# A change to a kernel

A Trainium2 kernel in raw Bass. Each change is traced through the code before it is run; then its result is given, and at the end why.

## The inputs

From the reference program:

~~~python
D_MODEL = 1024
BATCH = 1
SEQ = 512
DEPTH = 1
EPS = 1e-6
A_GROUPS = 8
A_GROUP_DIM = D_MODEL // A_GROUPS
A_WIDTH = A_GROUPS * A_GROUP_DIM
CHUNK = 128
B_HEADS = 8
B_HEAD_DIM = D_MODEL // 16
B_V_DIM = 2 * B_HEAD_DIM
QK_WIDTH = B_HEADS * 2 * B_HEAD_DIM
B_WIDTH = B_HEADS * B_V_DIM
Q_BLOCK = 128
IN_COLS = 2 * A_WIDTH + 2 * QK_WIDTH + B_WIDTH
N_GROUPS = 4
EXPERTS_PER_GROUP = 8
N_EXPERTS = N_GROUPS * EXPERTS_PER_GROUP
TOP_K = 2
D_EXPERT = D_MODEL // 4
MOE_BLOCK = 128
MEM_LEN = 256
HEAD_DIM = 64
NSA_HEADS = 8
NSA_GROUPS = 2
NSA_HPG = NSA_HEADS // NSA_GROUPS
NSA_WIDTH = NSA_HEADS * HEAD_DIM
KV_WIDTH = NSA_GROUPS * HEAD_DIM
CMP_BLOCK = 32
CMP_STRIDE = 16
CMP_HIDDEN = 256
SLC_BLOCK = 64
SLC_TOPK = 16
WINDOW = 512
NSA_Q_BLOCK = 64
FORCE = 1e6
CONV_WIDTH = 512
CONV_KSIZE = 31
MEM_HEADS = 4
MEM_HEAD_DIM = 128
MEM_WIDTH = MEM_HEADS * MEM_HEAD_DIM
N_BRANCH = 3
D_FF = -(-8 * D_MODEL // (3 * 256)) * 256
RMS_EPS = 1e-6
LN_EPS = 1e-5
def setup_inputs(seed=0):
    out = dict(first_inputs(seed))
    for name, value in second_inputs(seed + 1).items():
        if name != "x":
            out[name + "_2"] = value
    return out
def setup_inputs(seed=0):
    import zlib
    import numpy as np
    out = dict(_drawn_inputs(seed))
    spreads = {}
    factors = {'v_norm_g': 3.743,
     'b_s': 2.961,
     'q_norm_g': 4.238,
     'k_norm_g': 2.86,
     'lambda_k1': 5.195,
     'lambda_q2': 5.584,
     'sub_norm_g': 3.944,
     'b_gate': 3.786,
     'b_rg': 5.837,
     'b_re': 4.757,
     'norm_mix_2': 8.0,
     'nsa_qk_norm_2': 8.0,
     'cmp_pos_2': 46.296,
     'conv_b_2': 47.61,
     'conv_ln_g_2': 40.009,
     'conv_ln_b_2': 198.599,
     'norm_mem_2': 8.0,
     'mem_qk_norm_2': 8.0,
     'norm_ffn_2': 14.405}
    for name, (base, spread) in spreads.items():
        noise = np.random.default_rng([zlib.crc32(name.encode()), seed]).standard_normal(out[name].shape)
        drawn = base * np.exp(spread * noise) if base else spread * noise
        out[name] = __import__('jax').numpy.asarray(drawn.astype(out[name].dtype))
    for name, factor in factors.items():
        out[name] = (out[name] * factor).astype(out[name].dtype)
    return out
~~~

## The kernel

This version passes the check below. Parts that the changes do not touch are left out, as marked.

~~~python
from contextlib import ExitStack
import numpy as np
import concourse.bass as bass
from concourse import mybir
ALU = mybir.AluOpType
ACT = mybir.ActivationFunctionType
F32 = mybir.dt.float32
AX = mybir.AxisListType.X
P = 128
D = 1024
T = 512
KD = D // P
NT = T // P
HEADS1 = 8
EXPERTS, GROUPS, EPG, DFE = 32, 4, 8, 256
# ... lines 16 to 30 left out
RS = 4
R32 = mybir.dt.float32r
CPE = 3 * FE
PAIRS = EPG // 2
SLOTS = 64
# ... lines 36 to 47 left out
MOE0, MOE1 = C0["moe"], C0["moe"] + EXPERTS * CPE
CMP0, CMP1 = C0["cmp"], C0["cmp"] + 8
# ... lines 50 to 55 left out
def split_no(c):
    return c if c < MOE0 else c - (MOE1 - MOE0) - (CMP1 - CMP0 if c >= CMP1 else 0)
# ... lines 58 to 90 left out
def block_program(nc, xT, memT, stream, small, rows, outT, cT_dram, x_dram, gates_dram, tok_dram):
    with ExitStack() as ctx:
# ... lines 93 to 96 left out
        psum = ctx.enter_context(nc.psum_tensor("psum", [P, 8, 512], F32))
        area_at = -(-nc.sbuf_base // 32) * 32
# ... lines 99 to 103 left out
        high_at = -(-nc.sbuf_base // 32) * 32
# ... lines 105 to 136 left out
        weights_used = sem("weights_used")
# ... lines 138 to 141 left out
        def tile(i, n=512):
            return area[:, i, 0:n]
# ... lines 144 to 151 left out
        X = 0
        VA = K
        HF, HG, CBT = 48, 8, 24
        SQ1, XG, XT, LS = 48, 32, 16, 56
        HH, HL, Q2, QM, KSW, KM, VM, VSW, UP, CV, ON = 8, 16, 24, 28, 32, 34, 36, 38, 40, 4, 0
# ... lines 157 to 162 left out
        def rounded(name, first, shape):
            return nc.alloc_sbuf_tensor_at(name, shape, R32, offset=area_at + 2048 * first)
        xt = area[:, XT:XT + 8, :].rearrange("p (t a) b -> p t (a b)", t=NT)
        rows_in = area[:, 24:32, :].rearrange("p (q a) b -> p q (a b)", q=PAIRS)
# ... lines 167 to 176 stand in the diff
        rsl = [area[:, 58, 8 + PAIRS * x:8 + PAIRS * x + PAIRS] for x in range(2)]
        WCOL = EPG + 2
        cbx = row[:, 384:384 + NT * GROUPS * WCOL].rearrange("p (i g n) -> p i g n", i=NT, g=GROUPS)
        idx = nc.alloc_sbuf_tensor_at("idx", [P, 2 * PAIRS], mybir.dt.uint32, offset=area_at + 2048 * 58 + 64)
        posm = row[:, 0:160].rearrange("p (i e) -> p i e", i=NT)
        slot = row[:, 160:224]
        before = row[:, 256:384]
        flag = sb("flag", [1, 8])
        flag_i = ctx.enter_context(nc.sbuf_tensor("flag_i", [1, 8], mybir.dt.int32))
        st = {}
        for part in ("sq", "sum", "root", "out"):
            st["norm" + part] = sem(f"norm_{part}")
# ... lines 189 to 194 left out
        S = lambda name: st[name]
        HB = {"qk": 0, "kv": 16, "q2": 18, "km": 26}
        NB = {"n1": 0, "nx": 1, "nm": 2, "nf": 3}
# ... lines 198 to 313 left out
        def _(pool):
# ... lines 315 to 350 left out
            def split(lo, hi):
                turns = (hi - lo) // 12
                with pool.Fori(0, turns) as t:
                    for j in range(12):
                        low(t * 12 + (split_no(lo) + j + 1), lo + j)
                for c in range(lo + 12 * turns, hi):
                    low(split_no(c) + 1, c)
            def low(count, c):
                pool.wait_ge(w_hi, count)
                for n in (slice(0, 512), slice(512, CH)):
                    ins = nc.gpsimd.tensor_tensor(ring_lo[:, c % RS, n], ring[:, c % R, n],
                                                  ring_hi[:, c % RS, n].bitcast(F32), ALU.subtract)
                ins.then_inc(w_lo, 1)
# ... lines 364 to 370 left out
            for n in range(2 * KD):
                c = C0["gate1"] + RS + n
                low(split_no(c) + 1, c)
                if n % 2:
# ... lines 375 to 377 left out
                    nc.gpsimd.tensor_tensor(tr(YAL + k), tile(U + k), tr(YAH + k).bitcast(F32), ALU.subtract).then_inc(
# ... lines 379 to 386 left out
            nc.gpsimd.iota(slot, pattern=[[1, SLOTS]], base=1, channel_multiplier=0,
                           allow_small_or_imprecise_dtypes=True).then_inc(S("consts2"), 1)
            pool.wait_ge(S("consts2"), 1)
            nc.gpsimd.memset(before, 1.0).then_inc(S("consts2"), 1)
            pool.wait_ge(S("consts2"), 2)
            nc.gpsimd.affine_select(out=before, in_=before, compare_op=ALU.is_gt, fill=0.0, base=0,
                                    pattern=[[1, P]], channel_multiplier=-1).then_inc(S("consts2"), 1)
            nc.gpsimd.iota(cbx[:, :, :, EPG + 1], pattern=[[P, NT], [0, GROUPS]], base=0, channel_multiplier=1,
                           allow_small_or_imprecise_dtypes=True).then_inc(S("consts2"), 1)
# ... lines 396 to 407 left out
            crowded = pool.value_load(flag_i[0:1, 0:1], min_val=0, max_val=1)
            with pool.If(crowded == 1):
# ... lines 410 to 412 left out
                with pool.Fori(0, GROUPS) as g:
                    pool.wait_ge(S("fb_hid"), g * (EPG * FE) + 1)
                    for e in range(EPG):
                        pool.dma_start(tile(CBT + e), cT_dram[bass.ds(g * EPG + e, 1), :].partition_broadcast(
                            P).rearrange("p a n -> p (a n)")).then_inc(S("cb_in"), 16)
# ... lines 418 to 424 stand in the diff
                tap, c = divmod(s, 2)
                c += 2
                src, w = upad[:, c, tap:tap + T], par("convw", c * TAPS + tap)
                if tap == 0:
                    ins = nc.gpsimd.tensor_scalar(tile(CV + c), src, w, par("convb", c), ALU.mult, ALU.add)
                else:
                    term = tile(KVC + s % 2)
                    pool.wait_ge(S("conv_pool"), s - 1)
                    link(nc.gpsimd.tensor_scalar(term, src, w, 0.0, ALU.mult, ALU.add))
                    ins = nc.gpsimd.tensor_tensor(tile(CV + c), tile(CV + c), term, ALU.add)
                ins.then_inc(S("conv_pool"), 1)
            for n in range(3 * KD):
                for s in range(3 * n, min(3 * n + 3, 2 * TAPS)):
                    conv_step(s)
                c = C0["gate2"] + RS + n
                low(split_no(c) + 1, c)
            split(C0["merge2"] + RS, NCHUNK)
        @block.tensor
        def _(pe):
            def wait_chunk(c):
                pe.wait_ge(w_lo, split_no(c) + 1)
            def mm(out, lhsT, rhs, first, last):
                return nc.tensor.matmul(out, lhsT, rhs, start=first, stop=last)
# ... lines 448 to 453 left out
            def by_tile(c, bank, rhs, n=T, off=0, nk=KD, used=True):
# ... lines 455 to 457 left out
                if used:
                    ins.then_inc(weights_used, 1)
                return ins
            def token_sums(sq, k, last):
                for t in range(NT):
                    ins = mm(psum[:, t, 0:1], sq[:, P * t:P * t + P], ones[:, 0:1], k == 0, last)
                return ins
            def spread_rstd(count, bank=7):
                if count == 1:
                    pe.wait_ge(consts, 16)
                wide(4, 6)
                pe.wait_ge(S("rstd_ok"), count)
                for t in range(NT):
                    ins = mm(psum[:, bank, P * t:P * t + P], root[:, 1, t:t + 1].to_broadcast([P, P]), ident[:], True,
                             True)
                ins.then_inc(S("rstd_bc"), 1)
                wide(3, 6)
# ... lines 475 to 477 left out
            def norm_sum(name, sq, n=T, bank=7):
                for k in range(KD):
                    pe.wait_ge(S("normsq"), KD * NB[name] + k + 1)
                    ins = mm(psum[:, bank, 0:n], ones[:], sq(k), k == 0, k == KD - 1)
                ins.then_inc(S("normsum"), 1)
            def token_major(c, banks, lhs, nt, ready):
                for kp in range(4):
# ... lines 485 to 492 left out
                    ins.then_inc(weights_used, 1)
# ... lines 494 to 661 left out
            for m in range(2):
                k = KD - 1
                mm3(psum[:, m, :], parts(C0["out1"] + m, P * k, P * k + P), (tr(MGH + k), tr(MGL + k)), False,
                    True).then_inc(weights_used, 1)
# ... lines 666 to 690 left out
            pe.wait_ge(S("sq_sum"), KD - 2)
# ... lines 692 to 696 left out
            pe.wait_ge(S("consts2"), 4)
# ... lines 698 to 712 left out
            def turn_sel(g, p, bank):
                for i in range(NT):
                    ins = nc.tensor.transpose(psum[:, bank, P * i:P * i + P],
                                              sel[:, i, P * p:P * p + P].bitcast(F32), ident[:])
                ins.then_inc(S("sp_t"), 1)
            def weigh(g, p, bank, at, first=0):
                for i in range(NT):
                    ins = mm(psum[:, bank, at + first:at + WCOL], sel[:, i, P * p:P * p + P].bitcast(F32),
                             cbx[:, i, g, first:WCOL], i == 0, i == NT - 1)
                return ins
# ... lines 723 to 728 stand in the diff
                    return arrived(c, 0)
                def turn_rows(g, p, half):
                    pe.wait_ge(S(f"rows_in{p}"), 16 * (g + 1))
                    if p == 0 and g >= 2:
                        pe.wait_ge(S("sp_x"), 16 * (g - 1) - 1 + half)
# ... lines 734 to 740 left out
                def scatter(g, half, m):
                    if m == 0:
                        pe.wait_ge(S("sp_yl"), PAIRS * g + 2 * half + 2)
                        pe.wait_ge(S("sp_selT"), PAIRS * (g + 1))
                    if half == 0 and m < 2 and g < GROUPS - 1:
                        pe.wait_ge(S("sp_gd" if m else "sp_ga"), PAIRS * (g + 2))
                    elif g or half or m >= 2:
                        pe.wait_ge(S("sp_x"), KD * (2 * g + half) + m - 1)
                    for p in (2 * half, 2 * half + 1):
                        for x, t in enumerate((yt_hi, yt_lo)):
                            ins = mm(psum[:, 5 + m % 2, :], t[:, p, P * m:P * m + P], selT[g % 2][:, p, :],
                                     p % 2 == 0 and x == 0, p % 2 == 1 and x == 1)
                    ins.then_inc(S("sp_s"), 1)
# ... lines 754 to 784 left out
                def unit(g, n):
                    more = g < GROUPS - 1
                    if g == 0 and n < 12:
                        opening(n)
                    elif n < 4:
                        if n == 0 and more:
                            pe.wait_ge(S("sp_sel"), PAIRS * (g + 2))
                            pe.wait_ge(S("sp_selT"), PAIRS * (g + 1))
                            for p in range(PAIRS):
                                ins = weigh(g + 1, p, 7, WCOL * p)
                            ins.then_inc(S("sp_c"), 1)
                        if g:
                            scatter(g - 1, 1, 2 * n)
                            scatter(g - 1, 1, 2 * n + 1)
                    elif n < 8:
                        if more:
                            if n == 4:
                                pe.wait_ge(S("sp_cs"), 2 * (g + 2))
                            else:
                                pe.wait_ge(S("sp_selT"), PAIRS * (g + 1) + n - 4)
                            turn_sel(g + 1, n - 4, 7)
                    elif n < 12:
                        if more:
                            turn_rows(g + 1, n - 8, 0)
                            turn_rows(g + 1, n - 8, 1)
                    elif n < 16:
                        scatter(g, 0, 2 * n - 24)
                        scatter(g, 0, 2 * n - 23)
                def between(g, p, step):
                    if p == 0 and step in (1, 4, 7):
                        unit(g, step // 3)
                    elif p and step in (1, 4, 7, 10):
                        unit(g, 4 * p - 1 + step // 3)
                def first(g, p, kps):
                    for kp in kps:
                        w = [chunk(g, GC["h", p] + 2 * kp + ex) for ex in range(2)]
                        for k in (2 * kp, 2 * kp + 1):
                            if k == 0 or k == 4:
                                pe.wait_ge(S("sp_gd" if k else "sp_ga"), PAIRS * g + p + 1)
                            for ex in range(2):
                                s0 = P * p + SLOTS * ex
                                ins = mm(psum[SLOTS * ex:SLOTS * ex + SLOTS, p % 2, :],
                                         tile(HGS[g % 2] + k)[:, s0:s0 + SLOTS],
                                         w[ex][:, 512 * (k % 2):512 * (k % 2) + 512], k == 0, k == KD - 1)
                                if k == 2 * kp + 1:
                                    ins.then_inc(weights_used, 1)
                            between(g, p, k)
                def turn(g, p):
                    pe.wait_ge(S("sp_hid"), g * PAIRS + p + 1)
                    for f in range(FE):
                        ins = nc.tensor.transpose(psum[:, 2, P * f:P * f + P],
                                                  root[:, 0, 256 * (p % 2) + P * f:256 * (p % 2) + P * f + P],
# ... lines 837 to 853 stand in the diff
                            if p < PAIRS - 1:
                                between(g, p + 1, 8 + 2 * f + half)
# ... lines 856 to 858 left out
                for g in range(GROUPS):
                    first(g, 0, range(4))
                    for p in range(1, PAIRS):
                        first(g, p, (0, 1))
# ... lines 863 to 873 stand in the diff
                pe.wait_ge(S("rt_out"), 2)
                mm(psum[:, 5, :], ones[:], tile(SQ1), True, False)
# ... lines 876 to 881 left out
                with pe.Fori(0, GROUPS) as g:
                    for step, p in SEQ:
                        if step == "h":
                            pe.wait_ge(S("fb_hid"), g * (EPG * FE) + (2 * FE * p + 1))
                            pe.wait_ge(S("fb_add"), g * (PAIRS * KD) + (KD * max(p - 1, 0) + 1))
                            for kp in range(4):
                                for ex in range(2):
# ... lines 889 to 896 left out
                                    ins.then_inc(weights_used, 1)
                        else:
                            pe.wait_ge(S("fb_hid"), g * (EPG * FE) + (2 * FE * min(p + 2, PAIRS) + 1))
                            w2s = {}
                            for m in range(KD):
                                pe.wait_ge(S("fb_add"), g * (PAIRS * KD) + max(KD * p + m - 4 + 2, 1))
                                for x in range(4):
# ... lines 904 to 908 left out
                                             tile(HG + 4 * (p % 2) + FE * ex + f), x == 0, x == 3)
                                    if m == KD - 1:
# ... lines 911 to 916 stand in the diff
                    pe.wait_ge(loads[(MOE0 + i) % R], 16 * landed(c) + turns)
                    return ring[:, (MOE0 + i) % R, :]
                x, half = divmod(i - R, 2)
                pe.wait_ge(S(f"more{x}"), 16 * ((c - MOE0) // RM + 1) + turns)
# ... lines 921 to 935 stand in the diff
                for t in range(NT):
                    for kk in range(4):
                        k = 4 * kp + kk
                        if t == 0:
                            pe.wait_ge(S("normout"), KD * NB["nx"] + k + 1)
                        ins = mm3(psum[:, t, 0:256], tokens(HH, HL)(k, t), parts(c, 256 * kk, 256 * kk + 256),
                                  k == 0, k == KD - 1)
                ins.then_inc(weights_used, 1)
# ... lines 944 to 962 left out
            for kv in range(2):
                pe.wait_ge(S("kv_xp"), 4 * kv + 4)
                for q in range(4):
# ... lines 966 to 973 left out
                    ins.then_inc(weights_used, 1)
# ... lines 975 to 987 left out
            pe.wait_ge(S("normroot"), NB["nm"] + 1)
            normed("q2", q2_entries())
            pe.wait_ge(S("normout"), KD * NB["nm"] + 8)
            normed("km", km_entries(), prior=lambda j: pe.wait_ge(S("hdout"), HB["q2"] + 5 + j))
            for kp in range(4):
# ... lines 993 to 999 left out
                ins.then_inc(weights_used, 1)
            pe.wait_ge(S("hdout"), HB["km"] + 4)
            pe.wait_ge(S("vm_out"), 2)
            def gate2(n, ks):
# ... lines 1004 to 1010 left out
                if KD - 1 in ks:
                    ins.then_inc(weights_used, 1)
# ... lines 1013 to 1134 left out
            token_sums(tile(SCR2), 0, True).then_inc(S("normsum"), 1)
# ... lines 1136 to 1171 left out
        def _(act):
            def A(out, in_, f, bias=0.0, scale=1.0, accum=None):
                if accum is not None:
                    return nc.scalar.activation(out, in_, f, bias=bias, scale=scale, accum_out=accum)
                return nc.scalar.activation(out, in_, f, bias=bias, scale=scale)
            used = [0]
            def high(c):
                act.wait_ge(loads[c % R], 16 * landed(c))
                A(ring_hi[:, c % RS, :], ring[:, c % R, :], ACT.Copy).then_inc(w_hi, 1)
# ... lines 1181 to 1187 left out
            def norm(name, src, sq, n=T, ready=None, bank=7, then=None):
                for k in range(KD):
                    if ready is not None:
                        ready(k)
                    A(sq(k), src(k), ACT.Square).then_inc(S("normsq"), 1)
                if then is not None:
                    then()
                act.wait_ge(S("normsum"), NB[name] + 1)
                if n == T and name != "n2":
                    A(root[:, 1, 0:NT], psum[:, 0:NT, 0], ACT.Sqrt, bias=eps[:, 0:1], scale=1.0 / D).then_inc(
                        S("normroot"), 1)
                    return
                A(root[:, 0, 0:n], psum[:, bank, 0:n], ACT.Sqrt, bias=eps[:, 0:1], scale=1.0 / D).then_inc(
                    S("normroot"), 1)
# ... lines 1202 to 1271 left out
            for hf in range(2):
                follow(C0["vb"] + 4 * hf + 4)
                for t in range(NT):
                    A(vb[:, t, 512 * hf:512 * hf + 512], psum[:, 4 * hf + t, :], ACT.Copy).then_inc(S("v_out"), 1)
# ... lines 1276 to 1278 left out
            def gate1(u):
                if u % 2 == 0 and 2 <= u <= 4 * KD:
                    n = u // 2 - 1
                    act.wait_ge(weights_used, C0["gate1"] + n + 1)
                    if n >= 2:
                        act.wait_ge(S(f"gate_kept{n % 2}"), 16 * (n // 2))
                    A(tile(STAGE1 + n % 2), psum[:, 7, :], ACT.Copy).then_inc(S("gate_raw"), 1)
# ... lines 1286 to 1302 left out
            A(root[0:8, 0, :], psum[0:8, 6, :], ACT.Sqrt, eps[0:8, 0:1], 1.0 / P).then_inc(S("onroot"), 1)
            act.wait_ge(S("gates_in0"), 16 * 2 * KD)
            for j in range(2):
                for m in range(KD):
# ... lines 1307 to 1309 left out
                    if j and m:
                        act.wait_ge(S("merged"), m)
                        act.dma_start(tile(X + m - 1), xT[m - 1]).then_inc(x_in, 16)
            act.wait_ge(S("merged"), KD)
            act.dma_start(tile(X + KD - 1), xT[KD - 1]).then_inc(x_in, 16)
# ... lines 1315 to 1317 left out
            def preload(f, at):
                A(flag[0:1, at:at + 1], eps[0:1, 0:1], f)
            def x1_rows(m):
                act.wait_ge(S("xt_t"), m + 1)
                A(xt[:, :, P * m:P * m + P], psum[:, 4 + m % 2, :].rearrange("p (t n) -> p t n", t=NT),
                  ACT.Copy).then_inc(S("xt_out"), 1)
# ... lines 1324 to 1328 left out
            for m in range(KD - 1):
                after_out1(m)
                A(tile(SQ1 + m), tile(X + m), ACT.Square).then_inc(S("x1_sq"), 1)
                A(tile(XG + m), tile(X + m), ACT.Copy, 0.0, par("norm2", m)).then_inc(S("xg"), 1)
# ... lines 1333 to 1336 left out
            A(tile(SQ1 + KD - 1), tile(X + KD - 1), ACT.Square).then_inc(S("x1_sq"), 1)
            x1_rows(KD - 2)
            act.wait_ge(S("lg_mm"), 1)
            A(rs[:, 8, :], psum[:, 7, 256:260], ACT.Sqrt, eps[:, 0:1], 1.0 / D).then_inc(S("rt_root"), 1)
            x1_rows(KD - 1)
            preload(ACT.Exp, 3)
            act.wait_ge(S("rt_max"), 1)
            A(rt[:, 1, :, 0:GROUPS], rt[:, 1, :, 0:GROUPS], ACT.Exp).then_inc(S("rt_exp"), 1)
            act.wait_ge(S("rt_max"), 2)
            A(rs[:, 5, :], rs[:, 4, :], ACT.Exp).then_inc(S("rt_exp"), 1)
            preload(ACT.Silu, 4)
            def turned_sel(g, p, bank):
                act.wait_ge(S("sp_t"), g * PAIRS + p + 1)
                A(selT[g % 2][:, p, :], psum[:, bank, :], ACT.Copy).then_inc(S("sp_selT"), 1)
            def gathered():
                def rows_even(g, p):
                    act.wait_ge(S("sp_g"), 2 * (g * PAIRS + p) + 1)
                    A(area[:, HGS[g % 2]:HGS[g % 2] + 4, P * p:P * p + P],
                      psum[:, 5, :].rearrange("p (k n) -> p k n", k=4), ACT.Copy).then_inc(S("sp_ga"), 1)
                def silu(g, p):
                    act.wait_ge(weights_used, g * CPG + (C0["moe"] + GC["h", p] + 8))
                    if p == 0:
                        act.wait_ge(S("sp_cs"), 2 * (g + 1))
                    if p >= 2:
# ... lines 1361 to 1367 stand in the diff
                for p in range(PAIRS):
                    rows_even(0, p)
                silu(0, 0)
                for p in range(PAIRS):
# ... lines 1372 to 1390 stand in the diff
                    if more:
                        turned_sel(g + 1, 0, 7)
                    silu(g, 1)
# ... lines 1394 to 1400 stand in the diff
                    silu(g, 2)
# ... lines 1402 to 1413 stand in the diff
                with act.Fori(0, GROUPS) as g:
                    for n in range(EPG):
                        for f in range(FE):
# ... lines 1417 to 1422 stand in the diff
                dense()
# ... lines 1424 to 1433 stand in the diff
            follow(C0["vsw"] + 2)
            for t in range(NT):
                A(vsw[:, t, :], psum[:, t, 0:256], ACT.Copy).then_inc(S("vsw_out"), 1)
# ... lines 1437 to 1441 left out
            for j in range(2):
                follow(C0["kv2"] + 3 + j)
                A(tile(KVC + j), psum[:, 2 + j, :], ACT.Copy).then_inc(S("kv_raw"), 1)
            act.wait_ge(S("kv_raw"), 2)
            for j in range(2):
                src = tile(KVC + j).rearrange("p (n two) -> p two n", two=2)
                for g in range(2):
                    for par_ in range(2):
                        A(x2[64 * par_:64 * par_ + 64, j, g, :], src[64 * g:64 * g + 64, par_, :], ACT.Copy).then_inc(
# ... lines 1451 to 1462 left out
            for g in range(2):
                if g == 0:
                    A(vc[0:NCMP, :, :], psum[0:NCMP, 5, 0:128].rearrange("p (g n) -> p g n", g=2), ACT.Copy).then_inc(
                        S("cmp_out"), 1)
            act.wait_ge(S("cmp_mm"), 2)
            A(root[0:64, 0, 0:2 * NCMP], psum[0:64, 6, 0:2 * NCMP], ACT.Sqrt, eps[0:64, 0:1], 1.0 / 64).then_inc(
                S("cmp_root"), 1)
            act.wait_ge(S("cmp_out"), 4)
            norm("nm", lambda k: mem_tiles[:, k, :], lambda k: mem_sq[:, k, :], MEM,
                 ready=lambda k: act.wait_ge(mem_in, 16 * KD) if k == 0 else None, bank=0)
            act.wait_ge(S("normout"), KD * NB["nm"] + 8)
# ... lines 1474 to 1477 left out
            for t in range(2):
                A(tile(VM + t), psum[:, 6 + t, :], ACT.Copy).then_inc(S("vm_out"), 1)
            act.wait_ge(S("hdsum"), HB["km"] + 4)
            def gate2_out(n):
                act.wait_ge(weights_used, C0["gate2"] + n + 1)
                if n >= 2:
                    act.wait_ge(S(f"gate_kept{n % 2}"), 16 * (KD + n // 2))
                A(root[:, n % 2, :], psum[:, 7, :], ACT.Copy).then_inc(S("gate_raw"), 1)
# ... lines 1486 to 1489 left out
            def nsa_turned(u, x):
# ... lines 1491 to 1494 left out
                if x < 4:
                    A(tile(PT2 + x, n), psum[:, 4 + x % 2, 0:n], ACT.Copy).then_inc(S("npt"), 1)
                else:
                    A(nsa_cpt(x - 4), psum[0:NCMP, 4 + x % 2, 0:P], ACT.Copy).then_inc(S("npt"), 1)
# ... lines 1499 to 1581 left out
        def _(dve):
# ... lines 1583 to 1590 left out
            def split(hi, lo, raw):
                link(V.tensor_copy(hi, raw))
                return V.tensor_tensor(lo, raw, hi.bitcast(F32), ALU.subtract)
            def norm(name, src, raw, hi, lo, gain, n=T, bc=0):
                dve.wait_ge(S("normroot"), NB[name] + 1)
                if bc:
                    V.reciprocal(root[:, 1, 0:NT], root[:, 1, 0:NT]).then_inc(S("rstd_ok"), 1)
                    dve.wait_ge(S("rstd_bc"), bc)
                else:
                    link(V.reciprocal(root[:, 0, 0:n], root[:, 0, 0:n]))
                for k in range(KD):
                    ins = V.scalar_tensor_tensor(out=raw(k), in0=src(k), scalar=par(gain, k),
                                                 in1=psum[:, 7, :] if bc else root[:, 0, 0:n],
                                                 op0=ALU.mult, op1=ALU.mult)
                    if hi is not None:
                        link(ins)
                        ins = split(hi(k), lo(k), raw(k))
                    ins.then_inc(S("normout"), 1)
# ... lines 1609 to 1788 left out
                V.tensor_tensor(tile(SQ1), tile(SQ1), tile(SQ1 + k), ALU.add).then_inc(S("sq_sum"), 1)
# ... lines 1790 to 1817 left out
            V.tensor_tensor(GX[:, :, 0:GROUPS], gl, bc(rs[:, 0, :], GROUPS), ALU.subtract).then_inc(S("rt_max"), 1)
# ... lines 1819 to 1829 left out
            V.tensor_tensor(EQ[:, :, 0:EXPERTS], h1, h2, ALU.add).then_inc(S("rt_out"), 1)
            V.tensor_tensor(rs[:, 4, :], rs[:, 2, :], rs[:, 1, :], ALU.subtract).then_inc(S("rt_max"), 1)
# ... lines 1832 to 1837 left out
            def select(g, p):
                V.tensor_tensor(sel[:, :, P * p:P * p + P].rearrange("p i (e s) -> p i e s", e=2),
                                slot.unsqueeze(1).unsqueeze(1).to_broadcast([P, NT, 2, SLOTS]),
                                posm[:, :, g * EPG + 2 * p:g * EPG + 2 * p + 2].unsqueeze(3).to_broadcast(
                                    [P, NT, 2, SLOTS]), ALU.is_equal).then_inc(S("sp_sel"), 1)
# ... lines 1843 to 1848 left out
            V.tensor_scalar(flag_i[0:1, 0:1], flag[0:1, 0:1], float(SLOTS), None, ALU.is_gt).then_inc(S("flag_ok"), 1)
# ... lines 1850 to 1863 left out
            V.tensor_copy(cbx[:, :, :, 0:EPG], CB[:, :, 0:EXPERTS].rearrange("p i (g e) -> p i g e", g=GROUPS)).then_inc(
                S("rt_out"), 1)
            def gathered():
                def select_next(g):
                    dve.wait_ge(S("sp_t"), PAIRS * g)
                    for p in range(PAIRS):
                        select(g, p)
                def weighed(g):
# ... lines 1872 to 1878 left out
                    for ex in range(2):
                        half = slice(SLOTS * ex, SLOTS * ex + SLOTS)
# ... lines 1881 to 1893 left out
                                           op0=ALU.mult, op1=ALU.mult).then_inc(S("sp_hid"), 1)
                def turned(g, p):
                    dve.wait_ge(S("sp_T"), g * PAIRS + (p + 1))
# ... lines 1897 to 1902 stand in the diff
                                    ALU.subtract).then_inc(S("sp_yl"), 1)
# ... lines 1904 to 1911 stand in the diff
                rows_odd(0, 2)
                rows_odd(0, 3)
                hidden(0, 0)
                dve.wait_ge(S("sp_t"), PAIRS)
                select(1, 0)
                select(1, 1)
                turned(0, 0)
# ... lines 1919 to 1922 left out
                low(0, 0)
                turned(0, 1)
# ... lines 1925 to 1928 left out
                low(0, 1)
                rows_odd(1, 2)
                rows_odd(1, 3)
                turned(0, 2)
# ... lines 1933 to 1938 left out
                for g in range(1, GROUPS):
                    more = g < GROUPS - 1
# ... lines 1941 to 1949 left out
                    turned(g, 0)
                    hidden(g, 1)
                    low(g, 0)
                    turned(g, 1)
                    if g < GROUPS - 2:
                        select_next(g + 2)
                    if more:
                        rows_odd(g + 1, 0)
                    hidden(g, 2)
                    if more:
                        rows_odd(g + 1, 1)
                        rows_odd(g + 1, 2)
                    low(g, 1)
                    if more:
                        rows_odd(g + 1, 3)
                    turned(g, 2)
# ... lines 1966 to 1974 stand in the diff
                dve.wait_ge(S("fb_root"), 1)
                V.reciprocal(root[:, 0, :], root[:, 0, :]).then_inc(S("fb_root"), 1)
                dve.wait_ge(S("fb_root"), 2)
                for k in range(KD):
                    V.scalar_tensor_tensor(out=tile(HF + k), in0=tile(X + k), scalar=par("norm2", k), in1=root[:, 0, :],
# ... lines 1980 to 1984 left out
                with dve.Fori(0, GROUPS) as g:
                    dve.wait_ge(S("cb_in"), g * (16 * EPG) + 16 * EPG)
                    for step, p in SEQ:
# ... lines 1988 to 1997 left out
                        else:
                            for m in range(KD):
                                if m < KD - 1:
                                    dve.wait_ge(S("fb_y"), g * (PAIRS * (KD - 1)) + ((KD - 1) * p + m + 1))
                                else:
                                    dve.wait_ge(weights_used, g * CPG + (C0["moe"] + GC[step, p] + 4))
                                dve.wait_ge(S("fb_add"), g * (PAIRS * KD) + max(KD * (p - 1) + m + 2, 1))
                                V.tensor_tensor(tile(X + m), tile(X + m), psum[:, 4 + m % 4, :], ALU.add).then_inc(
                                    S("fb_add"), 1)
                dve.wait_ge(S("fb_add"), GROUPS * PAIRS * KD + 1)
                dve.sem_inc(S("sp_x"), 2 * GROUPS * KD)
            dve.wait_ge(S("flag_ok"), 1)
            crowded = dve.value_load(flag_i[0:1, 0:1], min_val=0, max_val=1)
            with dve.If(crowded == 1):
# ... lines 2012 to 2017 stand in the diff
            link(V.memset(upad[:, :, 0:TAPS - 1], 0.0))
            pos = sml[:, S0["pos"][0]:S0["pos"][1]].rearrange("p (k l) -> p k l", k=2)
            dve.wait_ge(S("stored"), 16 * KD)
            for kv in range(2):
                dve.wait_ge(S("kv_x2"), 4 * kv + 4)
                for g in range(2):
                    src = x2[:, kv, g, :].rearrange("p (n l) -> p l n", l=8)
                    for lh in range(2):
                        ins = V.tensor_tensor(xp[kv][:, 8 * lh:8 * lh + 8, g, :], src[:, :, lh:lh + NCMP],
                                              pos[:, kv, 8 * lh:8 * lh + 8].unsqueeze(2).to_broadcast([P, 8, NCMP]),
                                              ALU.add)
# ... lines 2029 to 2037 left out
            for g in range(2):
                s = slice(NCMP * g, NCMP * g + NCMP)
# ... lines 2040 to 2047 left out
            def splits(u):
                if 1 <= u <= 4:
                    dve.wait_ge(S("nov"), u)
                    split(tr(ONH + u - 1), tr(ON + u - 1), tile(ON + u - 1)).then_inc(S("br_split"), 1)
                if u >= 8 and u % 4 == 0:
                    j = u // 4 - 2
                    dve.wait_ge(S("mov"), j + 1)
                    split(tr(OMH + j), tr(OMS[j]), tile(OMS[j])).then_inc(S("br_split"), 1)
            attention("mem", between=splits)
            dve.wait_ge(S("ln_sum"), 1)
            for c in range(CONVT):
                V.scalar_tensor_tensor(out=tile(CV + c), in0=psum[:, 6, :], scalar=-1.0 / (CONVT * P), in1=tile(CV + c),
                                       op0=ALU.mult, op1=ALU.add).then_inc(S("ln_d"), 1)
            dve.wait_ge(S("mov"), 4)
            split(tr(OMH + 3), tr(OMS[3]), tile(OMS[3])).then_inc(S("br_split"), 1)
# ... lines 2063 to 2067 left out
            for c in range(CONVT):
                dve.wait_ge(S("ln_out"), c + 1)
                split(tr(CVH + c), tr(CV + c), tile(CV + c)).then_inc(S("br_split"), 1)
            shared = 0
            for p in range(4):
                done = {0: 0, 1: 0}
                for e, (m, br) in enumerate(merge_order(p)):
# ... lines 2075 to 2078 left out
                    if merge_freed(p, m, br):
                        dve.wait_ge(weights_used, C0["merge2"] + merge_freed(p, m, br))
# ... lines 2081 to 2085 left out
                    if done[m % 2] == 3:
# ... lines 2087 to 2089 left out
                        split(tr(MGH2[m]), tr(GATES2[1][m]), g[1]).then_inc(S("merged"), 1)
            dve.wait_ge(x_in, 8 * KD + 2 * 16 * KD)
            for m in range(KD):
                if m >= 2:
                    add_square("nf", SCR2, m - 1)
                dve.wait_ge(weights_used, C0["out2"] + m + 1)
                V.tensor_tensor(tile(X3 + m), psum[:, m % 4, :], tile(X3 + m), ALU.add).then_inc(S("x_added"), 1)
# ... lines 2097 to 2180 left out
~~~

## The check

Each version is built for the chip and then run in the instruction-level simulator with its race detector on. The run must end, and the outputs must be finite and agree with the reference within bounds. A version can fail by a data race, a semaphore race, a deadlock, NaN or inf, wrong values, a read of memory that it has not written, or a refusal by the build. The simulator fills memory that was never written with NaN and refuses most reads of bytes that still belong to an earlier tile.

## Change 1, to the kernel above

~~~diff
--- before.py
+++ after.py
@@ -167,10 +167,12 @@
         yt_hi = rounded("yt_hi", 32, [P, PAIRS, D])
         yt_lo = rounded("yt_lo", 40, [P, PAIRS, D])
         sel = nc.alloc_sbuf_tensor_at("sel", [P, NT, 512], R32, offset=high_at)
-        selT = [nc.alloc_sbuf_tensor_at(f"selT{x}", [P, PAIRS, 512], R32, offset=high_at + 4 * 512 * (NT + x * PAIRS))
+        selT = [nc.alloc_sbuf_tensor_at(f"selT{x}", [P, PAIRS, 512], R32, offset=high_at + 4 * 512 * (NT + 2 * x * PAIRS))
                 for x in range(2)]
         ring2 = [nc.alloc_sbuf_tensor_at(f"more{x}", [P, 2, CH], F32, offset=at) for x, at in enumerate(
-            (high_at + 4 * 512 * (NT + 2 * PAIRS), area_at + 2048 * XT, area_at + 2048 * (XT + 4)))]
+            (high_at + 4 * 512 * (NT + PAIRS), area_at + 2048 * XT, area_at + 2048 * (XT + 4)))]
+        LAST2 = (0, 7)
+        LASTX = (5, 6, 1, 2, 3, 4, 5, 6)
         HGS = (HG, HF)
         hT = [area[:, 56 + x, 0:256].rearrange("p (f n) -> p f n", f=FE) for x in range(2)]
         cs = [area[:, 58, PAIRS * x:PAIRS * x + PAIRS] for x in range(2)]
@@ -418,7 +420,19 @@
             with pool.Else():
                 for g in range(1, GROUPS):
                     fetch(g)
-            split(MOE1, CMP0)
+            pool.wait_ge(weights_used, MOE1 - 4)
+            low(split_no(MOE1) + 1, MOE1)
+            low(split_no(MOE1 + 1) + 1, MOE1 + 1)
+            for n, (a, b) in enumerate(((0, 1), (2, 3), (0, 2))):
+                pool.wait_ge(S("normsq"), KD * NB["nx"] + max(a, b) + 1)
+                if n == 2:
+                    pool.wait_ge(S("consts2"), 6)
+                nc.gpsimd.tensor_tensor(tile(Q2 + a), tile(Q2 + a), tile(Q2 + b), ALU.add).then_inc(S("consts2"), 1)
+            pool.wait_ge(S("sp_x"), KD * 2 * GROUPS)
+            low(split_no(MOE1 + 2) + 1, MOE1 + 2)
+            low(split_no(MOE1 + 3) + 1, MOE1 + 3)
+            for c in range(MOE1 + RS, CMP0):
+                low(split_no(c) + 1, c)
             split(CMP1, C0["gate2"] + RS)
             pool.wait_ge(S("conv_u"), CONVT)
             def conv_step(s):
@@ -723,6 +737,14 @@
             for p in range(PAIRS):
                 pe.wait_ge(S("sp_sel"), p + 1)
                 weigh(0, p, p, 0, EPG + 1).then_inc(S("sp_c"), 1)
+            def nx_sums():
+                pe.wait_ge(S("consts2"), 7)
+                token_sums(tile(Q2), 0, False)
+                pe.wait_ge(S("sq_sum"), KD - 2 + 1)
+                token_sums(tile(Q2 + 4), 4, False)
+                pe.wait_ge(S("sq_sum"), KD - 2 + 2)
+                token_sums(tile(Q2 + 6), 6, True).then_inc(S("normsum"), 1)
+                spread_rstd(2)
             def gathered():
                 def chunk(g, c):
                     c += C0["moe"] + g * CPG
@@ -837,17 +859,18 @@
                                                   ident[:])
                     ins.then_inc(S("sp_T"), 1)
                 def second(g, p):
+                    last = g == GROUPS - 1 and p == PAIRS - 1
                     pe.wait_ge(S("sp_hT"), g * PAIRS + p + 1)
                     if g == 0 and p == 0:
                         pe.wait_ge(S("sp_selT"), PAIRS)
-                    if g or p:
+                    if (g or p) and not last:
                         pe.wait_ge(S("sp_yl"), g * PAIRS + p)
                     for f in range(FE):
                         w = [chunk(g, GC["w", p] + 2 * f + ex) for ex in range(2)]
                         for half in range(2):
                             for ex in range(2):
                                 s0 = SLOTS * ex
-                                ins = mm(psum[s0:s0 + SLOTS, 3 + half, :], hT[p % 2][:, f, s0:s0 + SLOTS],
+                                ins = mm(psum[s0:s0 + SLOTS, LAST2[half] if last else 3 + half, :], hT[p % 2][:, f, s0:s0 + SLOTS],
                                          w[ex][:, 512 * half:512 * half + 512], f == 0, f == FE - 1)
                                 if half:
                                     ins.then_inc(weights_used, 1)
@@ -863,11 +886,32 @@
                         turn(g, p - 1)
                         first(g, p, (2, 3))
                         second(g, p - 1)
-                    unit(g, 15)
+                    if g < GROUPS - 1:
+                        unit(g, 15)
                     turn(g, PAIRS - 1)
+                    if g == GROUPS - 1:
+                        unit(g, 15)
                     second(g, PAIRS - 1)
+                g = GROUPS - 1
+                def last_scatter(p, m):
+                    for x, t in enumerate((yt_hi, yt_lo)):
+                        ins = mm(psum[:, LASTX[m], :], t[:, p, P * m:P * m + P], selT[g % 2][:, p, :],
+                                 p % 2 == 0 and x == 0, p % 2 == 1 and x == 1)
+                    return ins
+                pe.wait_ge(S("sp_yl"), PAIRS * g + PAIRS - 1)
+                for m in range(4):
+                    if m < 2:
+                        pe.wait_ge(S("sp_x"), KD * 2 * g + KD - 1 + m)
+                    last_scatter(PAIRS - 2, m)
                 for m in range(KD):
-                    scatter(GROUPS - 1, 1, m)
+                    if m % 4 == 0:
+                        pe.wait_ge(S("sp_yl"), PAIRS * GROUPS + m // 4)
+                    if m >= 6:
+                        pe.wait_ge(S("sp_x"), KD * (2 * g + 1) + m - 5)
+                    if m >= 4:
+                        last_scatter(PAIRS - 2, m)
+                    last_scatter(PAIRS - 1, m).then_inc(S("sp_s"), 1)
+                nx_sums()
             def dense():
                 for q in range(PAIRS):
                     pe.wait_ge(S(f"rows_in{q}"), 16)
@@ -911,6 +955,7 @@
                                         ins.then_inc(weights_used, 1)
                                 if m < KD - 1:
                                     ins.then_inc(S("fb_y"), 1)
+                nx_sums()
             def arrived(c, turns):
                 i = (c - MOE0) % RM
                 if i < R:
@@ -921,15 +966,10 @@
                 return ring2[x][:, half, :]
             pe.wait_ge(S("flag_ok"), 1)
             crowded = pe.value_load(flag_i[0:1, 0:1], min_val=0, max_val=1)
-            with pe.If(crowded == 1):
+            with pe.If(crowded == 0):
+                gathered()
+            with pe.Else():
                 dense()
-            with pe.Else():
-                gathered()
-            for k in range(KD):
-                pe.wait_ge(S("normsq"), KD * NB["nx"] + k + 1)
-                ins = token_sums(tile(Q2 + k), k, k == KD - 1)
-            ins.then_inc(S("normsum"), 1)
-            spread_rstd(2)
             for kp in range(2):
                 c = C0["vsw"] + kp
                 wait_chunk(c)
@@ -1361,7 +1401,7 @@
                         act.wait_ge(S("sp_T"), g * PAIRS + (p - 1))
                     A(root[:, 0, 256 * (p % 2):256 * (p % 2) + 256], psum[:, p % 2, 0:256], ACT.Silu, 0.0,
                       rsl[g % 2][:, p:p + 1]).then_inc(S("sp_silu"), 1)
-                def high(g, p):
+                def high_pair(g, p):
                     act.wait_ge(weights_used, g * CPG + (C0["moe"] + GC["w", p] + 4))
                     A(yt_hi[:, p, :].rearrange("p (a b) -> p a b", a=2), psum[:, 3:5, :], ACT.Copy).then_inc(
                         S("sp_yh"), 1)
@@ -1372,19 +1412,19 @@
                     turned_sel(0, p, (4, 7)[p % 2])
                 silu(0, 1)
                 turned_sel(1, 0, 7)
-                high(0, 0)
+                high_pair(0, 0)
                 turned_sel(1, 1, 7)
                 turned_sel(1, 2, 7)
                 silu(0, 2)
                 turned_sel(1, 3, 7)
                 rows_even(1, 0)
                 rows_even(1, 1)
-                high(0, 1)
+                high_pair(0, 1)
                 rows_even(1, 2)
                 rows_even(1, 3)
                 silu(0, 3)
-                high(0, 2)
-                high(0, 3)
+                high_pair(0, 2)
+                high_pair(0, 3)
                 for g in range(1, GROUPS):
                     more = g < GROUPS - 1
                     silu(g, 0)
@@ -1394,7 +1434,7 @@
                     if more:
                         turned_sel(g + 1, 1, 7)
                         turned_sel(g + 1, 2, 7)
-                    high(g, 0)
+                    high_pair(g, 0)
                     if more:
                         turned_sel(g + 1, 3, 7)
                         rows_even(g + 1, 0)
@@ -1402,12 +1442,25 @@
                     if more:
                         rows_even(g + 1, 1)
                         rows_even(g + 1, 2)
-                    high(g, 1)
+                    high_pair(g, 1)
                     if more:
                         rows_even(g + 1, 3)
                     silu(g, 3)
-                    high(g, 2)
-                    high(g, 3)
+                    if more:
+                        high_pair(g, 2)
+                        high_pair(g, 3)
+                g = GROUPS - 1
+                preload(ACT.Sqrt, 5)
+                act.wait_ge(S("sp_t"), PAIRS * GROUPS)
+                high(MOE1)
+                high(MOE1 + 1)
+                high_pair(g, 2)
+                act.wait_ge(S("sp_s"), KD * 2 * g)
+                high(MOE1 + 2)
+                high(MOE1 + 3)
+                act.wait_ge(weights_used, MOE1)
+                for x in range(2):
+                    A(yt_hi[:, PAIRS - 1, 512 * x:512 * x + 512], psum[:, LAST2[x], :], ACT.Copy).then_inc(S("sp_yh"), 1)
             def dense():
                 act.wait_ge(S("fb_sum"), 1)
                 A(root[:, 0, :], psum[:, 5, :], ACT.Sqrt, bias=eps[:, 0:1], scale=1.0 / D).then_inc(S("fb_root"), 1)
@@ -1417,6 +1470,9 @@
                             act.wait_ge(weights_used, g * CPG + (C0["moe"] + GC["h", n // 2] + 7 + n % 2))
                             act.wait_ge(S("fb_hid"), g * (EPG * FE) + (max(FE * n + f - 1, 0) + 1))
                             A(root[:, f, :], psum[:, 4 * (n % 2) + 2 * f, :], ACT.Silu).then_inc(S("fb_silu"), 1)
+                preload(ACT.Sqrt, 5)
+                for c in range(RS):
+                    high(MOE1 + c)
             act.wait_ge(S("flag_ok"), 1)
             crowded = act.value_load(flag_i[0:1, 0:1], min_val=0, max_val=1)
             with act.If(crowded == 1):
@@ -1424,10 +1480,7 @@
             with act.Else():
                 gathered()
             used[0] = MOE1
-            def loads2():
-                for c in range(RS):
-                    high(MOE1 + c)
-            norm("nx", lambda k: tile(X + k), lambda k: tile(Q2 + k), then=loads2,
+            norm("nx", lambda k: tile(X + k), lambda k: tile(Q2 + k),
                  ready=lambda k: act.wait_ge(S("sp_x"), KD * (2 * GROUPS - 1) + k + 1))
             for k in range(KD):
                 act.dma_start(x_dram[k], tile(X + k)).then_inc(S("stored"), 16)
@@ -1897,6 +1950,13 @@
                     V.tensor_copy(hT[p % 2], psum[:, 2, 0:256].rearrange("p (f n) -> p f n", f=FE)).then_inc(
                         S("sp_hT"), 1)
                 def low(g, p):
+                    if g == GROUPS - 1 and p == PAIRS - 1:
+                        for x in range(2):
+                            dve.wait_ge(S("sp_yh"), PAIRS * GROUPS + x)
+                            c = slice(512 * x, 512 * x + 512)
+                            V.tensor_tensor(yt_lo[:, p, c], psum[:, LAST2[x], :], yt_hi[:, p, c].bitcast(F32),
+                                            ALU.subtract).then_inc(S("sp_yl"), 1)
+                        return
                     dve.wait_ge(S("sp_yh"), g * PAIRS + (p + 1))
                     V.tensor_tensor(yt_lo[:, p, :].rearrange("p (a b) -> p a b", a=2), psum[:, 3:5, :],
                                     yt_hi[:, p, :].bitcast(F32).rearrange("p (a b) -> p a b", a=2),
@@ -1904,8 +1964,8 @@
                 def scattered(g, half, lo, hi):
                     for m in range(lo, hi):
                         dve.wait_ge(S("sp_s"), KD * (2 * g + half) + m + 1)
-                        V.tensor_tensor(tile(X + m), tile(X + m), psum[:, 5 + m % 2, :], ALU.add).then_inc(
-                            S("sp_x"), 1)
+                        bank = LASTX[m] if (g, half) == (GROUPS - 1, 1) else 5 + m % 2
+                        V.tensor_tensor(tile(X + m), tile(X + m), psum[:, bank, :], ALU.add).then_inc(S("sp_x"), 1)
                 rows_odd(0, 0)
                 rows_odd(0, 1)
                 weighed(0)
@@ -1966,9 +2026,12 @@
                     scattered(g, 0, 0, 2)
                     hidden(g, 3)
                     scattered(g, 0, 2, 6)
+                    if not more:
+                        turned(g, 3)
                     low(g, 2)
                     scattered(g, 0, 6, 8)
-                    turned(g, 3)
+                    if more:
+                        turned(g, 3)
                 low(GROUPS - 1, 3)
                 scattered(GROUPS - 1, 1, 0, 8)
             def dense():
@@ -2012,6 +2075,9 @@
                 dense()
             with dve.Else():
                 gathered()
+            for k in (4, 6):
+                dve.wait_ge(S("normsq"), KD * NB["nx"] + k + 2)
+                V.tensor_tensor(tile(Q2 + k), tile(Q2 + k), tile(Q2 + k + 1), ALU.add).then_inc(S("sq_sum"), 1)
             norm("nx", lambda k: tile(X + k), lambda k: tile(SCR2 + k), lambda k: tr(HH + k), lambda k: tr(HL + k),
                  "normmix", bc=2)
             normed("kv", kv_entries(), lambda j, to: tile(to))
~~~

### Trace

1. Hunks in order.
- `selT` and `ring2`: `selT[1]` and `more0` change places; `LAST2 = (0, 7)` and `LASTX = (5, 6, 1, 2, 3, 4, 5, 6)` are new.
- Pool: `split(MOE1, CMP0)` becomes gated `low` calls plus three adds on `Q2`, counted on `consts2`.
- PE: `nx_sums` (banks 0-3, 6 and 7), called at the end of both paths. The last `second` goes to banks 0 and 7, the last scatter to the `LASTX` banks. If/Else is swapped.
- ACT: local `high` becomes `high_pair`; outer `high` loads chunks MOE1..MOE1+3 inside both paths; the last `yt_hi` is copied in halves.
- DVE: last `low` in halves, scatter banks from `LASTX`, `turned(3,3)` moved earlier, two adds on `Q2` counted on `sq_sum`.

2. Space swap. In 2048-byte units from `high_at`: `sel` 0-3, `selT[0]` 4-7, `more0` 8-11, `selT[1]` 12-15. The extent is unchanged. The gates suggest that `ring_hi` lies over 0-7 and `ring_lo` over 8-15, but their placement and MOE1 % 4 are left out. If so, `high(MOE1)` and its successor need `sel` dead. `act.wait_ge(S("sp_t"), PAIRS * GROUPS)` waits for all 16 selection transposes, and the `weigh` of group 3 precedes them on PE. `high(MOE1 + 2)` waits `sp_s` 48, the last scatter of group 2, which read `selT[0]`. `low(MOE1 + 2)` waits `sp_x` 64, after the last read of `selT[1]`. The gates agree with that layout.

3. Does `more0` still hold live weights when Pool writes after `weights_used >= MOE1 - 4`? With `split` stepping by 12 and 48 chunks per group, RM = 12 and R = 6 is the consistent reading. `more0` then holds i = 6, 7, whose last chunks are MOE1-6 and MOE1-5. These belong to `second(3,2)` and precede the final four. Closed under that reading by `pool.wait_ge(weights_used, MOE1 - 4)`.

4. Names. Inside ACT's `gathered`, a local `high` would have hidden the outer one; all printed uses become `high_pair`, so `high(MOE1)` reaches the chunk version. `preload` and `flag` exist. The Pool adds touch SBUF only, and tile operands are F32.

5. Does the new order deadlock in group 3? PE: `turn(3,3)`, `unit(3,15)`, `second(3,3)`. `unit(3,15)` scatters m = 6, 7, waiting `sp_x` 48+5 = 53 and 54. DVE's `scattered(g, 0, 2, 6)` reaches 54 before `turned(3,3)`. `turned` waits `sp_T` 16, which PE signals before `unit`. `low(3,2)` waits `sp_yh` 15 from `high_pair(g, 2)`, behind two chunk copies whose loads depend on earlier chunks. PE's final m = 0 waits `sp_x` 48+8-1 = 55 and m = 1 waits 56; `scattered(g, 0, 6, 8)` supplies both. No cycle in the printed lines.

6. Banks of the last `second`. Bank 0 was read by `silu` and `hidden` for p = 2; bank 7 served `turn_sel` before. `sp_hT` 16 comes from `turned(3,3)`, which follows `hidden(3,3)` on DVE, so bank 0 is free. Dropping the `sp_yl` wait is sound for banks 0 and 7, as banks 3 and 4 are no longer written there. The halves of `yt_lo` give `sp_yl` 16 and 17; PE waits `PAIRS * GROUPS + m // 4` = 16 for m 0-3 and 17 for m 4-7. Columns `P * m` match those halves.

7. Banks of the last scatter. m = 0..7 use 5, 6, 1, 2, 3, 4, 5, 6. Bank 1: `hidden(3,3)` is finished through `sp_hT`. Bank 2: `turned(3,3)` likewise. Banks 3 and 4: `low(3,2)` is done through `sp_yl` 15. Reuse of bank 5 at m = 6 waits 56+1 = 57, so m = 0 was read; m = 7 waits 58, so m = 1 was read.

8. The counts for `nx_sums`. `consts2` shows four printed increments, matching `pe.wait_ge(S("consts2"), 4)`; the adds make 5, 6, 7. The third add waits 6, so both partial sums have landed. Tile Q2 becomes 0+1+2+3, Q2+4 becomes 4+5, Q2+6 becomes 6+7: all eight squares once. `sq_sum` goes on from 6 to 7 and 8. The arithmetic closes.

9. Which banks does `nx_sums` write, and are their readers done? `token_sums(tile(Q2), 0, False)` runs t = 0..3 and writes `psum[:, t, 0:1]`: banks 0, 1, 2, 3, with start set. Its only gate is `pe.wait_ge(S("consts2"), 7)`.
- Count 7 needs the add for (2, 3), which waits `normsq` KD*1 + 3 + 1 = 12.
- The twelfth square is k = 3, and ACT's `ready` for it waits `sp_x` KD*7 + 3 + 1 = 60.
- `sp_x` stands at 56 before the last scatter, so 60 means DVE has finished m = 0..3.
Those are banks 5, 6, 1, 2. DVE's m = 4 reads `LASTX[4]` = bank 3 and increments to 61. Nothing on this chain requires 61.

10. Does another wait cover bank 3? PE's `sp_x` waits in the last scatter reach only 57 and 58. `sp_yl` 17 concerns `low`, before DVE's scatter adds. Pool's wait for `sp_x` 64 stands after the three adds, so `consts2` 7 can come first. `sq_sum` 7 does imply squares up to k = 5, thus `sp_x` 62, but PE waits for it only after the first `token_sums`. DVE's own order puts m = 4 after m = 3, while PE was released by m = 3. So the DVE read of bank 3 for m = 4 and the PE write to bank 3, t = 3, are unordered. The matmul even overwrites column 0 of that sum. The Trainium skill's PSUM page says that two engines on one bank and quadrant must be guarded by semaphore, and that start clears bits over the whole bank.

11. How wide is the window? DVE begins m = 4 soon after m = 3, whereas the other chain passes a square and Pool adds. In time the read probably finishes first, so values may stay right; but a detector that goes by ordering sees no edge. Before the change, token sums used banks 0-3 while the scatters used 5 and 6, so no such edge was needed.

12. The rest. `spread_rstd` on bank 7 follows `normsum` and the full chain, after `low` read bank 7. The dense path calls `nx_sums` after its adds; its banks 4-7 do not meet banks 0-3, so the fault concerns the gathered path, which the inputs take if no expert exceeds 64 slots.

13. Weighing. Deadlock and wrong counts were followed and closed; the layout rests partly on unseen lines. The one open access is bank 3: `tensor_tensor` of m = 4 against `token_sums` t = 3. The forecast is a data race in PSUM, with a pass possible only if the detector judges by time or the dense path is taken.

Verdict before the run: it fails with a data race (chance of passing: 24 in 100).

### Result

The version failed with a data race.

~~~text
PsumBankConflict: PSUM bank conflict (core 0): PE WRITE(psum) and the earlier DVE READ(psum) both use PSUM bank 3, partitions 0-31, and nothing orders them: the earlier instruction is DVE instruction #606 and engine PE is only synchronized with DVE instructions through #605.
Prior Instruction I-15228 : DVE TensorTensor wait:S[sp_s]>=61 out=[dt.float32@area_set+2048:[[30720, 128], [1, 512]]] in=[dt.float32@area_set+2048:[[30720, 128], [1, 512]], dt.float32@psum_set+1536:[[4096, 128], [1, 512]]] op=AluOpType.add  update:S[sp_x]++1
Current Instruction I-5686 :  PE Matmult out=[dt.float32@psum_set+1536:[[4096, 128], [1, 1]]] in=[dt.float32@ones_set:[[128, 128], [1, 1]], dt.float32@area_set+12672:[[30720, 128], [1, 128]]] start_tensor_calc=True stop_tensor_calc=False tile_size=(128, 128) tile_position=(0, 0) 
~~~

## Trying a fix

Steps 9 and 10 found this. DVE I-15228, with `sp_s` >= 61, is m = 4 reading bank 3; PE I-5686 is `token_sums` at t = 3. `consts2` 7 implies only `sp_x` 60, through #605; PE needs 61 before `nx_sums()`, in `gathered` only.

~~~diff
--- before.py
+++ after.py
@@ -912,4 +912,5 @@
                         last_scatter(PAIRS - 2, m)
                     last_scatter(PAIRS - 1, m).then_inc(S("sp_s"), 1)
+                pe.wait_ge(S("sp_x"), KD * (2 * g + 1) + 5)
                 nx_sums()
             def dense():
~~~

With g = 3 the wait asks for 8 * 7 + 5 = 61, the increment of the m = 4 add, so bank 3 is read before PE writes it. Banks 1 and 2 are covered too, and bank 0 by `sp_yl`. PE has already issued all eight scatters, so DVE can reach 61 and no deadlock arises. The risk left is a second fault in the unseen ring layout or in the rest of the change. Chance of passing: 85 in 100.

The patched version passed the check.

The run confirms that waiting for `sp_x` 61 orders the bank 3 read before the token sums; the patched version was not run on a chip. The patch cures the fault. It gives up the overlap of the t = 0 to 2 sums with the m = 4 add, although only t = 3 needs the wait. The same wait could also stand inside `nx_sums`, where the dense path's `sem_inc` to 64 would meet it.

## Why change 1 failed

The deciding rule, that two engines on one bank and quadrant need something that orders them, stands in the message and the Trainium skill's PSUM page. Before the change the last scatter stayed in banks 5 and 6, apart from the token sums' banks 0 to 3.

On a chip (not run) the read likely ends first, since the write comes only after a square and Pool adds; an overlap would raise the collision error and could spoil values, so harm is unsettled.

The trace in hindsight. The cause was reached, and steps 9 and 10 decided it. Step 12 says of the dense path "its banks 4-7 do not meet banks 0-3"; that holds for the adds only, since the dense Silu reads `4 * (n % 2) + 2 * f`, banks 0, 2, 4 and 6. Steps 2 and 3 rested on left-out placement and ring constants, and steps 6 and 7 partly on the unseen body of `hidden`. The failing run settles step 13's doubts: the reported DVE instruction belongs to the gathered path, so that path was taken, and the detector judges by ordering. The pass of the patched version supports steps 2 to 8 in the simulator only, and no second fault showed.

To carry over. When work moves to other PSUM banks, or the gate of work that writes them changes, list every bank that the later work writes and check that some wait orders it after the last access by another engine to the same quadrants of each bank. A wait for the data it consumes need not do so.
